# A change to a kernel

A Trainium2 kernel in raw Bass. Each change is traced through the code before it is run; then its result is given, and at the end why.

## The inputs

From the reference program:

~~~python
D_MODEL = 2048
BATCH = 1
SEQ = 256
DEPTH = 1
HEAD_DIM = 128
N_HEADS = 4
BRANCH_WIDTH = N_HEADS * HEAD_DIM
N_BRANCHES = 4
DIFF_DIM = HEAD_DIM // 2
IDX_HEADS = 16
IDX_DIM = 64
TOPK_MAX = 256
DILATED_CONFIGS = ((128, 1), (512, 4), (2048, 16))
N_BUCKETS = 32
MAX_DISTANCE = 2048
BLOCK_Q = 128
RMS_EPS = 1e-6
N_BIAS_HEADS = 3 * N_HEADS
QKV_COLS = 3 * BRANCH_WIDTH
IN_SIZES = (N_BRANCHES * BRANCH_WIDTH, N_BRANCHES * D_MODEL, QKV_COLS, IDX_HEADS * IDX_DIM,
            IDX_DIM, IDX_HEADS, QKV_COLS, N_HEADS, QKV_COLS, QKV_COLS)
IN_OFFSETS = tuple(int(o) for o in np.cumsum(IN_SIZES)[:-1])
N_IN = int(sum(IN_SIZES))
MIX_WIDTH = D_MODEL
GROUP_WIDTH = MIX_WIDTH // 4
N_HEADS_PER_MIXER = GROUP_WIDTH // HEAD_DIM
CHUNK = 128
SHORT_CONV = 3
CONFORMER_CONV = 31
POOL_WINDOWS = (2, 4, 8, 16)
POOL_GROUP = GROUP_WIDTH // len(POOL_WINDOWS)
D_FF = ((8 * D_MODEL // 3 + 255) // 256) * 256
PLE_DIM = 256
EPS = 1e-6
A_COLS = 2 * GROUP_WIDTH
def setup_inputs(seed=0):
    out = dict(first_inputs(seed))
    for name, value in second_inputs(seed + 1).items():
        if name != "x":
            out[name + "_2"] = value
    return out
def setup_inputs(seed=0):
    import zlib
    import numpy as np
    out = dict(_drawn_inputs(seed))
    spreads = {}
    factors = {'diff_lk1': 5.892,
     'diff_lq2': 6.225,
     'diff_subln_w': 3.534,
     'sgu_ln_g_2': 6.134,
     'sgu_ln_b_2': 33.152,
     'sgu_b_2': 4.474,
     'cf_conv_b_2': 5.005,
     'cf_ln_g_2': 3.726,
     'cf_ln_b_2': 8.0,
     'norm_ple_g_2': 34.9,
     'pool_scale_2': 3.158,
     'norm_ffn_g_2': 3.449}
    for name, (base, spread) in spreads.items():
        noise = np.random.default_rng([zlib.crc32(name.encode()), seed]).standard_normal(out[name].shape)
        drawn = base * np.exp(spread * noise) if base else spread * noise
        out[name] = jnp.asarray(drawn.astype(out[name].dtype))
    for name, factor in factors.items():
        out[name] = (out[name] * factor).astype(out[name].dtype)
    return out
~~~

## The kernel

This version passes the check below. Parts that the changes do not touch are left out, as marked.

~~~python
from contextlib import ExitStack
import numpy as np
import concourse.bass as bass
from concourse import mybir
F32 = mybir.dt.float32
F32R = mybir.dt.float32r
I32 = mybir.dt.int32
ACT = mybir.ActivationFunctionType
ALU = mybir.AluOpType
AX = mybir.AxisListType
NEG = -1.0e30
TAKEN = -3.0e38
# ... lines 13 to 28 left out
def flat(ap):
    return ap.rearrange("p a b -> p (a b)")
# ... lines 31 to 34 left out
        self.number, self.name, self.kind, self.W, self.cols, self.parts = number, name, kind, W, cols, parts
        self.first, self.last = first, first + len(parts) - 1
# ... lines 37 to 39 left out
        self.freed = self.crossed = 0
# ... lines 41 to 52 left out
def plan(A):
# ... lines 54 to 109 left out
    def down(js, turn):
# ... lines 111 to 139 left out
    freed, crossed = {True: 0, False: 0}, 0
    for g in groups:
        freed[g.by_act] += g.kind != "S"
        g.freed = freed[g.by_act]
# ... lines 144 to 149 left out
def fills(units):
    def first(name):
# ... lines 152 to 169 left out
        after, slot = free.pop(0)
# ... lines 171 to 194 left out
def build_hybrid(nc, A, C, out, scratch):
    with ExitStack() as ctx:
        def sem(name):
            return ctx.enter_context(nc.semaphore(name))
        def sb(name, shape, dt=F32, where=None):
            return (where or ctx).enter_context(nc.sbuf_tensor(name, shape, dt))
        hi = [sb(f"hi{i}", [128, UNIT], F32R) for i in range(H)]
        raw, lo = [], []
        for i in range(R):
# ... lines 204 to 209 stand in the diff
        for b in range(4):
            with ExitStack() as here:
                sb(f"below raw in Y{b}", [128, b * UNIT], F32, here) if b else None
                in_raw = sb(f"raw in Y{b}", [128, UNIT], F32, here)
            with ExitStack() as here:
                sb(f"below lo in Y{b}", [128, b * UNIT], F32, here) if b else None
                blocks.append((in_raw, sb(f"lo in Y{b}", [128, UNIT], F32R, here)))
        YHL = sb("YHL", [128, 4, 2, 4, 256], F32R)
        YH, YL = [[YHL[:, b, n, :, :] for b in range(4)] for n in range(2)]
# ... lines 219 to 237 left out
        with ExitStack() as p1:
# ... lines 239 to 242 left out
            YN = sb("YN", [128, 2, 512], F32, p1)
# ... lines 244 to 253 left out
        with ExitStack() as p1:
            GSFH = sb("GSFH", [128, 4, 4, 128], F32R, p1)
            GSFL = sb("GSFL", [128, 4, 4, 128], F32R, p1)
            GCG = sb("GCG", [128, 1024], F32, p1)
# ... lines 258 to 270 left out
        M, THG = [M0[:, :], M1[:, :], M2[:, :], M3[:, :]], [THG0[:, :], THG1[:, :]]
        with ExitStack() as p2:
            sb("below X", [128, 8192], F32, p2)
            X = sb("X", [128, 2, 2048], F32, p2)
# ... lines 275 to 290 left out
        with ExitStack() as p4:
            S1B = sb("S1B", [128, 512], F32, p4)
            SU3 = sb("SU3", [128, 512], F32, p4)
            CG = sb("CG", [128, 1024], F32, p4)
            THF = sb("THF", [128, 1024], F32, p4)
            HB = sb("HB", [128, 2, 512], F32, p4)
# ... lines 297 to 333 left out
        SUB, lam, pr, s2 = small(1), small(1), small(2), small(2)
# ... lines 335 to 349 left out
        bank_act, bank_dve, crossed = sem("bank_act"), sem("bank_dve"), sem("crossed")
# ... lines 351 to 367 left out
        flip_turned, flip_high, flip_low = sem("flip_turned"), sem("flip_high"), sem("flip_low")
        branch_added, fw_landed = sem("branch_added"), sem("fw_landed")
        xr_landed = [sem(f"xr_landed{i}") for i in range(4)]
        ss1_made, h_made, ss2_made, ss3_made, ss4_made, ss5_made = [sem(n) for n in (
            "ss1_made", "h_made", "ss2_made", "ss3_made", "ss4_made", "ss5_made")]
# ... lines 373 to 381 left out
            "spatial_dotted", "sgu_made", "pool_ready", "pool_dotted")]
        mix_high, mix_low, short_taps = sem("mix_high"), sem("mix_low"), sem("short_taps")
# ... lines 384 to 390 stand in the diff
        half_done, r5_made, scaled_act, scaled_dve, out_stored = [sem(n) for n in (
            "half_done", "r5_made", "scaled_act", "scaled_dve", "out_stored")]
# ... lines 393 to 402 left out
        def block_of(j):
            return j % 2
        def turned(n):
            return n + 1 - sum(m < n for m in MOVES)
# ... lines 407 to 417 stand in the diff
            return g.name[1] + (GATES if g.name[0] == "S" else 0)
        def copied(g, n):
            return sum_copied, 4 * order(g) + {"P1": 1, "P5": 2, "U2": 3, "U3": 4}[n]
        def opened(m, n):
            return gate_made, 2 * m + {"t1": 1, "t0": 2}[n]
        def second_gate(m):
            return up_made, m + 1
        def gates(m, n):
            return gates_ready, 3 * m + {"N2": 1, "N1 t1": 2, "N1 t0": 3}[n]
        def gate(j, n):
            return gate_made, 2 * GATES + 3 * j + {"t1": 1, "t0": 2, "gated": 3}[n]
        def up(j, n):
            return up_made, GATES + 3 * j + {"t0": 1, "t1": 2, "hidden": 3}[n]
# ... lines 431 to 438 left out
        def quarter(g, name):
            n = g.banks[name]
            c = slice(512 * (n % 2), 512 * (n % 2) + 512)
# ... lines 442 to 445 left out
        def halves(g):
            name, n = g.name
# ... lines 448 to 454 stand in the diff
        ATTEND = {s + i: (b, i) for b, s, n in ((0, 32, 6), (1, 43, 6), (2, 59, 11), (3, 75, 6)) for i in range(n)}
        OUT, MIXERS, OUT2 = [named[n].first for n in (("out", 0), ("cf", 0), ("out2", 0))]
        EARLY = (MIXERS + 26, MIXERS + 29, MIXERS + 30)
        ATTENDED = {38: 0, 49: 1, 72: 2, 81: 3}
# ... lines 459 to 474 stand in the diff
        TAPS = [(j, c) for j in range(31) for c in range(2)]
        CONV = {MIXERS + 7 + 9 * h + i: (h, TAPS[2 + CHUNK * i if i else 0:2 + CHUNK * i + CHUNK]) for h in range(2) for i in range(9)}
# ... lines 477 to 494 left out
        def cols(f):
            return X[:, :, 512 * f:512 * f + 512]
        def scale_cols(gcol, f):
            return [VC[:, gcol + 4 * f + k:gcol + 4 * f + k + 1] for k in range(4)]
        outv = out[0].rearrange("(t p) n -> p t n", p=128)
        xv = A["x"][0].rearrange("(t p) n -> p t n", p=128)
        def sync_program(e):
# ... lines 502 to 521 left out
            for t in range(2):
                for f in (3, 2):
                    fs = slice(512 * f, 512 * f + 512)
                    e.wait_ge(scaled_dve, 2 * t + 4 - f)
# ... lines 526 to 538 stand in the diff
                             (VR[64:68, :], vec("cf_conv_b_2")), (VR[68:72, :], vec("cf_ln_g_2")),
                             (VR[72:76, :], vec("cf_ln_b_2")), (VR[76:80, :], vec("pool_scale_2")),
# ... lines 541 to 544 left out
                e.dma_start(dst, src).then_inc(vr_landed, 16)
            e.wait_ge(rb_filled, 1)
            e.dma_start(RB[0:32, :], A["rel_bias"]).then_inc(rb_landed, 16)
            for dst, src in ((OH[0:33, :, :], C["c_oh"]), (CM[:, :], C["c_cm"]), (FB, rows(A["fox_b_f"], 4)),
                             (LQ[:, 0:64], rows(A["diff_lq1"], 64)), (LQ[:, 64:128], rows(A["diff_lk1"], 64)),
                             (LQ[:, 128:192], rows(A["diff_lq2"], 64)), (LQ[:, 192:256], rows(A["diff_lk2"], 64))):
                e.dma_start(dst, src).then_inc(oh_landed, 16)
            e.dma_start(FC, C["c_fc"]).then_inc(fc_landed, 16)
            e.wait_ge(bias_made, 1)
            e.dma_start(scratch[0:8, :], G[0:8, 0, :]).then_inc(bias_out, 16)
            e.dma_start(scratch[8:12, :], G[0:4, 1, :]).then_inc(bias_out, 16)
# ... lines 556 to 567 stand in the diff
            e.dma_start(LG[:, 1, :], rows(A["sgu_ln_b_2"], 512)).then_inc(mixers_landed, 16)
            e.dma_start(BS[:, :], rows(A["sgu_b_2"], 512)).then_inc(mixers_landed, 16)
# ... lines 570 to 577 stand in the diff
            def three(dst, A2, B2, first, last):
                e.matmul(dst, A2[0], B2[0], start=first, stop=False, skip_group_check=True)
                e.matmul(dst, A2[0], B2[1], start=False, stop=False, skip_group_check=True)
                return e.matmul(dst, A2[1], B2[0], start=False, stop=last, skip_group_check=True)
            def operand(name, kb):
                if name in ("branch", "out", "out2", "down"):
                    return YH[kb // 4][:, kb % 4, :], YL[kb // 4][:, kb % 4, :]
                if name == "proj":
                    return PH[:, kb, :], PL[:, kb, :]
                return XH[:, kb, :], XL[:, kb, :]
            def await_operand(g, i):
# ... lines 589 to 593 left out
                elif name == "branch":
                    e.wait_ge(flip_low, n // 4 + 1)
                elif name == "out":
                    e.wait_ge(flip_low, MERGED + i + 1)
                elif name in ("cf", "v2", "u2", "zd", "scc", "sch", "bg"):
                    e.wait_ge(flip_low, FIRST + i + 1)
                elif name == "out2":
                    e.wait_ge(mix_low, i + 1)
                elif name == "down":
                    e.wait_ge(flip_low, HIDDEN + n // 4 + i + 1)
                elif name == "proj":
                    e.wait_ge(pt_made, 1)
                else:
                    e.wait_ge(flip_low, THIRD + i + 1)
# ... lines 608 to 616 left out
            def bank_free(g):
                name, n = g.name
                if name == "branch" and n >= 4:
                    m, k = (n - 4) // 2, n % 2
                    if k == 1:
                        e.wait_ge(*opened(m, "t1"))
# ... lines 623 to 626 left out
                if name == "out" and n == 0:
                    e.wait_ge(*opened(GATES - 1, "t0"))
                    e.wait_ge(*gates(GATES - 1, "N1 t1"))
# ... lines 630 to 633 left out
                if name == "down" and n == 0:
                    e.wait_ge(*up(0, "t0"))
                    e.wait_ge(*gate(1, "t1"))
                elif name == "down" and n == 1:
                    e.wait_ge(*up(1, "t0"))
                elif name == "down" and n == 2:
                    e.wait_ge(bank_dve, freed(("down", 0)))
                elif name == "down" and n == 3:
                    e.wait_ge(*gate(1, "t0"))
                    e.wait_ge(*up(1, "t1"))
                elif name == "down" and n < LAST_DOWN:
                    turn, f = divmod(n, 4)
                    if f == 0:
                        e.wait_ge(bank_dve, freed(("down", n - 1)))
                    elif f == 1:
                        e.wait_ge(*gate(turn + 1, "t1"))
                        e.wait_ge(*up(turn + 1, "t0"))
                    elif f == 2:
                        e.wait_ge(*gate(turn + 1, "t0"))
                        e.wait_ge(*up(turn + 1, "t1"))
                    else:
                        e.wait_ge(bank_dve, freed(("down", n - 3)))
                elif name == "down" and n == LAST_DOWN:
                    e.wait_ge(bank_dve, freed(("down", n - 1)))
                elif name == "down" and n == LAST_DOWN + 1:
                    e.wait_ge(*gate(10, "t0"))
                    e.wait_ge(*up(10, "t1"))
# ... lines 661 to 663 left out
            def gates_free(m, name):
# ... lines 665 to 669 left out
                elif name == "C":
                    if m:
                        e.wait_ge(*gates(m - 1, "N1 t1"))
                elif name == "D" and m == 0:
                    e.wait_ge(flip_low, 4)
                elif name == "D":
                    e.wait_ge(bank_dve, freed(("branch", 2 * m + 2)))
            def mixed_free(j, name):
                if name == "A":
                    if j == 0:
                        e.wait_ge(flip_low, SECOND + 1)
# ... lines 681 to 683 left out
                    else:
                        e.wait_ge(bank_dve, freed(("down", 4 * (j - 2) + 1)))
                elif name == "D" and j == 1:
                    e.wait_ge(*gate(0, "t0"))
                elif name == "D" and j:
                    e.wait_ge(bank_dve, freed(("down", 4 * (j - 2) + 2)))
                elif name == "B":
                    if j == 0:
                        e.wait_ge(ss3_made, 4)
                    elif j == 1:
                        e.wait_ge(*gate(0, "t1"))
            def mixed(u):
# ... lines 696 to 701 left out
                t0, t1 = slice(0, 128), slice(128, 256)
# ... lines 703 to 754 left out
            def unit(u):
# ... lines 756 to 780 left out
                for j, (_, kb) in enumerate(part):
                    first = i == 0 and j == 0
# ... lines 783 to 887 left out
            def attend(b, i):
                h = value_of(b, i)
                if h is not None:
                    n, hs = HEAD0[b] + h, slice(128 * h, 128 * h + 128)
                    src, v = h % 2, V2[:, b % 2]
# ... lines 893 to 903 left out
                    e.matmul(OB[:, 0:128], PS[:, src, 256:384], v[:, 0, hs], start=True, stop=True).then_inc(values_dotted, 1)
                turn = turn_of(b, i)
                if turn:
                    h, src = turn
# ... lines 908 to 950 left out
            def merge(f):
                src = M[f].rearrange("p (t n) -> p t n", t=2)
                e.wait_ge(*added(3, f))
                e.wait_ge(flip_low, MERGED + f)
                flip(lambda t, k: src[:, t, 128 * k:128 * k + 128], 1)
            def turn_h(n, f):
                e.wait_ge(flip_low, n)
                flip(lambda t, k: X[:, t, 512 * f + 128 * k:512 * f + 128 * k + 128], 1)
            def spatial():
# ... lines 960 to 962 left out
                e.wait_ge(flip_low, FIRST + 4)
# ... lines 964 to 972 left out
            def side(u):
# ... lines 974 to 994 left out
                if u in ATTENDED and ATTENDED[u] == 3:
                    attended(3)
# ... lines 997 to 1003 stand in the diff
                    e.wait_ge(ss2_made, 4)
                    e.matmul(psB[:, 0, 0:256], ONE, ST[:, 0, :], start=True, stop=True).then_inc(sb_dotted, 1)
# ... lines 1006 to 1026 left out
                if u in TURN2:
                    e.wait_ge(bank_dve, freed(("out2", TURN2[u])))
                    turn_h(SECOND + TURN2[u], TURN2[u])
                if u == P_TURN:
                    ps = psB[:, 1, 0:512].rearrange("p (k t) -> p k t", k=2)
                    e.wait_ge(p_landed, 16)
                    e.wait_ge(flip_low, HIDDEN + 11)
# ... lines 1034 to 1037 left out
                if u in TURNH:
                    j = TURNH[u]
                    e.wait_ge(*up(j, "hidden"))
                    e.wait_ge(flip_low, HIDDEN + j)
                    flip(lambda t, k: HB[:, t, 128 * k:128 * k + 128], 1)
                if u in TURN3:
                    e.wait_ge(bank_dve, freed(("down", LAST_DOWN + TURN3[u])))
# ... lines 1045 to 1062 left out
        def scalar_program(e):
# ... lines 1064 to 1068 left out
            def split(u):
# ... lines 1070 to 1078 left out
                e.activation(hi[u % H][:, 0:m], raw[slot][:, 0:m], ACT.Copy).then_inc(hi_made, 1)
            def first_split(u, ks):
                for k in ks:
                    s = slice(512 * k, 512 * k + 512)
                    e.wait_ge(first_landed[u][k], 16)
                    e.activation(hi[u][:, s], raw[u][:, s], ACT.Copy).then_inc(first_high if k < 3 else hi_made, 1)
            def high(n, dst, pair, scale):
                ps = c4(psB[:, pair, :])
                e.wait_ge(flip_turned, turned(n))
                if isinstance(scale, float):
                    e.activation(dst, ps, ACT.Copy, scale=scale).then_inc(flip_high, 1)
                else:
                    for k in range(4):
# ... lines 1092 to 1099 stand in the diff
                    e.wait_ge(made, f)
                finish(e.activation(JK, src[:, 0, fs], ACT.Square, accum_out=dst[:, f:f + 1]))
                e.activation(JK, src[:, 1, fs], ACT.Square, accum_out=dst[:, 4 + f:5 + f]).then_inc(made, 1)
            def input_squares(half):
                for t in range(2):
# ... lines 1105 to 1108 left out
                    e.activation(flat(YN[:, :, :]), X0[:, t, 1024 * half:1024 * half + 1024], ACT.Square,
                                 accum_out=ssp[:, 2 * t + half:2 * t + half + 1]).then_inc(squares_made, 1)
            def turn_x(f, ks=range(4)):
                for k in ks:
# ... lines 1113 to 1115 left out
                    e.activation(XH[:, c, :], quads[f][:, k, :], ACT.Copy, scale=NW[:, c:c + 1]).then_inc(xh_made, 1)
            def attend(b, i, u):
                h = value_of(b, i)
                if h is not None and b == 2:
                    hs = slice(128 * h, 128 * h + 128)
                    e.wait_ge(values_dotted, HEAD0[b] + h + 1)
                    if h == 0:
                        e.wait_ge(flip_low, 2)
# ... lines 1124 to 1130 left out
                if turn:
# ... lines 1132 to 1136 left out
                    e.activation(PS[:, h % 2, :], PT, ACT.Copy).then_inc(probs_copied, 1)
# ... lines 1138 to 1165 left out
            def part_high(src, block, scale):
                e.activation(YH[block], src, ACT.Copy, scale=scale).then_inc(mix_high, 1)
            def side(u):
# ... lines 1169 to 1178 left out
                if u == 6:
                    e.wait_ge(vec_turned, 1)
                    e.activation(VC[:, :], psB[:, 1, 0:93], ACT.Copy)
                    e.activation(CW[:, :], psB[:, 1, 512:636], ACT.Copy, scale=0.5).then_inc(vec_made, 1)
                    e.wait_ge(rx_spread, 1)
                    e.activation(RX[:, :], psB[:, 0, 0:256], ACT.Copy).then_inc(rx_copied, 1)
                if u == 7:
                    e.wait_ge(bias_dotted, 1)
                    e.activation(G[0:8, 0, :], psB[0:8, 0, 0:384], ACT.Copy)
                    e.activation(G[0:4, 1, :], psB[0:4, 0, 512:896], ACT.Copy).then_inc(bias_made, 1)
                if u == 12:
# ... lines 1190 to 1193 left out
                    e.activation(WI2[:, 1, :], SPREAD[:, 1, 0:16], ACT.Copy, scale=rw[:, 1:2]).then_inc(wi_made, 1)
# ... lines 1195 to 1207 left out
                if u == 26:
                    e.wait_ge(cum_dotted, 1)
                    e.activation(cq, OB[:, 0:8], ACT.Copy).then_inc(cq_made, 1)
                if u in ATTEND:
                    attend(*ATTEND[u], u)
                if u in MOVEDA:
# ... lines 1214 to 1225 stand in the diff
                if u == MIXERS + 2:
                    e.wait_ge(sb_dotted, 1)
                    e.activation(SB[:, :], psB[:, 0, 0:256], ACT.Copy).then_inc(sb_made, 1)
                if u in (MIXERS + 6, MIXERS + 15):
                    h = (u - MIXERS - 6) // 9
                    cs = slice(2 * h, 2 * h + 2)
# ... lines 1232 to 1259 left out
                if u == MIXERS + 26:
                    e.wait_ge(channels_summed, 1)
                    e.activation(ST[:, 0, :], psB[:, 0, 0:256], ACT.Copy, scale=1.0 / 512).then_inc(cm_made, 1)
# ... lines 1263 to 1278 left out
                if u in TURN2:
                    f = TURN2[u]
                    high(SECOND + f, XH[:, 4 * f:4 * f + 4, :], 1, scale_cols(32, f))
# ... lines 1282 to 1287 stand in the diff
                if u in TURN3:
                    f = TURN3[u]
                    high(THIRD + f, XH[:, 4 * f:4 * f + 4, :], 1, scale_cols(48, f))
            def mixed(u):
# ... lines 1292 to 1294 left out
                first, third, gates_sum = (GS1B, GSU3, GCG) if early else (S1B, SU3, CG)
                if role == "a":
# ... lines 1297 to 1301 left out
                    elif j:
                        e.wait_ge(*up(j - 1, "hidden"))
                    else:
                        e.wait_ge(sf_low, 2)
                    e.activation(first[:, :], quarter(g, "A"), ACT.Copy).then_inc(sum_copied, 1)
                elif role == "x":
# ... lines 1308 to 1310 left out
                    elif j:
                        e.wait_ge(*up(j - 1, "hidden"))
                    e.activation(gates_sum[:, 512:1024], quarter(g, "C"), ACT.Copy).then_inc(sum_copied, 1)
                elif role == "f":
                    e.wait_ge(unit_done, u + 1)
                    e.activation(gates_sum[:, 0:512], quarter(g, "A"), ACT.Copy).then_inc(sum_copied, 1)
                elif role == "e":
                    e.wait_ge(unit_done, u + 1)
                    if j and early:
                        e.wait_ge(*opened(j - 1, "t1"))
                    e.activation(third[:, :], quarter(g, "A"), ACT.Copy).then_inc(sum_copied, 1)
                elif role == "p0" and early:
# ... lines 1323 to 1326 left out
                    e.wait_ge(*opened(j, "t1"))
# ... lines 1328 to 1331 left out
                elif role == "p0":
                    e.wait_ge(*gate(j, "t1"))
# ... lines 1334 to 1348 left out
            def post(g):
                name, n = g.name
                ps = bank(g)
                def take(dst):
                    e.wait_ge(unit_done, g.last + 1)
                    e.activation(dst, ps, ACT.Copy).then_inc(bank_act, 1)
                if name == "narrow":
                    e.wait_ge(unit_done, g.last + 1)
                    e.activation(KI[0:84, :], ps[0:84, 0:256], ACT.Copy).then_inc(bank_act, 1)
                elif g.kind == "T2":
# ... lines 1359 to 1362 left out
                    e.activation(halves(g), sums(g)[1], ACT.Copy).then_inc(crossed, 1)
# ... lines 1364 to 1373 left out
                elif name == "v":
# ... lines 1375 to 1378 left out
                    e.activation(V2[:, n % 2, 1, :], ps[:, 512:1024], ACT.Copy, scale=rx[:, 1:2]).then_inc(bank_act, 1)
                elif name == "gate":
                    e.wait_ge(unit_done, g.last + 1)
                    e.wait_ge(flip_low, 3 if n == 0 else 4)
# ... lines 1383 to 1386 left out
                elif name == "out":
# ... lines 1388 to 1391 left out
                    e.wait_ge(h_made, n + 1)
                    squares(n, X, ss2, ss2_made)
                elif name == "v2":
# ... lines 1395 to 1397 left out
                    e.activation(B[:, 0, 512:1024], ps[:, 512:1024], ACT.Copy, scale=sr[:, 1:2]).then_inc(bank_act, 1)
# ... lines 1399 to 1438 left out
            for u in range(n_units):
# ... lines 1440 to 1448 left out
                if u == SUMS:
                    e.wait_ge(sf_sum, 2)
                    e.activation(SFH[:, :, :, :], SS[:, :, :, :], ACT.Copy).then_inc(sf_high, 1)
# ... lines 1452 to 1459 left out
            for m, (t, c, n) in enumerate(LAST):
# ... lines 1461 to 1470 left out
                for f in range(2):
                    fs = slice(512 * f, 512 * f + 512)
                    e.activation(PJ[:, t, fs], PJ[:, t, fs], ACT.Copy, scale=r5[:, t:t + 1]).then_inc(scaled_act, 1)
# ... lines 1474 to 1477 left out
        def vector_program(e):
# ... lines 1479 to 1507 left out
            def split(u):
# ... lines 1509 to 1512 left out
                e.tensor_tensor(lo[slot][:, 0:m], raw[slot][:, 0:m], hi[u % H][:, 0:m].bitcast(F32),
                                ALU.subtract).then_inc(lo_made, 1)
            def mixed(u):
# ... lines 1516 to 1521 left out
                def form(dst, p, q):
# ... lines 1523 to 1525 left out
                    e.tensor_tensor(of[dst], of[p], of[q], ALU.subtract).then_inc(form_made, 1)
# ... lines 1527 to 1541 left out
            def gate_up(u):
# ... lines 1543 to 1546 left out
                if role == "d":
                    e.wait_ge(*copied(g, "U3"))
                    finish(e.tensor_tensor(sums1, sums1, third[:, :], ALU.add))
                    e.wait_ge(unit_done, g.first + STEPS.index("p3") + 1)
                    e.tensor_tensor(sums1, sums1, quarter(g, "D"), ALU.add).then_inc(gate_made, 1)
                elif role == "p0":
                    e.wait_ge(unit_done, g.first + STEPS.index("d") + 1)
# ... lines 1554 to 1559 left out
            def ended(g):
# ... lines 1561 to 1563 left out
                if name == "gs":
                    e.tensor_tensor(GS1B[:, :], GS1B[:, :], quarter(g, "B"), ALU.add).then_inc(up_made, 1)
# ... lines 1566 to 1577 stand in the diff
                finish(e.tensor_tensor(T[:, :, :], XH[:, 0:8, :].bitcast(F32), XL[:, 0:8, :].bitcast(F32), ALU.add))
                e.tensor_tensor(S3, A11, A21, ALU.subtract)
                finish(e.tensor_tensor(S1, A21, A22, ALU.add))
                finish(e.tensor_tensor(S2, S1, A11, ALU.subtract))
                e.tensor_tensor(S4, A12, S2, ALU.subtract).then_inc(sf_sum, 1)
            def forms_low(n):
                F, FH, FL = (GSS, GSFH, GSFL) if n == 1 else (SS, SFH, SFL)
                e.wait_ge(sf_high, n)
                e.tensor_tensor(FL[:, :, :, :], F[:, :, :, :], FH[:, :, :, :].bitcast(F32), ALU.subtract).then_inc(sf_low, 1)
            def low(n, dst, dstH, pair, scale):
                ps, dH = c4(psB[:, pair, :]), dstH.bitcast(F32)
                e.wait_ge(flip_high, n + 1)
                if isinstance(scale, float):
                    e.scalar_tensor_tensor(out=dst, in0=ps, scalar=scale, in1=dH, op0=ALU.mult,
                                           op1=ALU.subtract).then_inc(flip_low, 1)
                else:
                    for k in range(4):
# ... lines 1595 to 1606 stand in the diff
                for q in range(4):
                    x = e.scalar_tensor_tensor(out=to[:, :, q, :], in0=m[:, :, q, :], scalar=scale, in1=h[:, :, q, :],
                                               op0=ALU.mult, op1=ALU.subtract)
                x.then_inc(flip_low, 1)
# ... lines 1611 to 1625 left out
            def first_split(u, ks):
                for k in ks:
# ... lines 1628 to 1632 left out
                    e.tensor_tensor(lo[u][:, s], raw[u][:, s], hi[u][:, s].bitcast(F32),
                                    ALU.subtract).then_inc(first_low if k < 3 else lo_made, 1)
# ... lines 1635 to 1644 left out
            def lambda_dots():
# ... lines 1646 to 1650 left out
                e.tensor_reduce(s2, w, AX.X, ALU.add).then_inc(lam_dot, 1)
# ... lines 1652 to 1675 left out
            def forget_head(h):
# ... lines 1677 to 1683 left out
                e.scalar_tensor_tensor(out=NM[:, h, 256:384], in0=L[i][:, 0:128], scalar=cq[:, h:h + 1],
                                       in1=rev(CM[:, :], 127, 128), op0=ALU.subtract, op1=ALU.subtract).then_inc(nm_made, 1)
            def attend(b, i):
                h = value_of(b, i)
                if h is not None and b != 2:
                    hs, z = slice(128 * h, 128 * h + 128), Z2[:, b % 2]
                    e.wait_ge(values_dotted, HEAD0[b] + h + 1)
                    if h == 0:
                        e.wait_ge(bank_dve, freed(("z", b)))
                        if b:
                            e.wait_ge(flip_low, b)
# ... lines 1695 to 1793 left out
            def part_low(src, block, scale, n):
                e.wait_ge(mix_high, n)
                e.scalar_tensor_tensor(out=YL[block], in0=src, scalar=scale,
                                       in1=YH[block].bitcast(F32), op0=ALU.mult,
                                       op1=ALU.subtract).then_inc(mix_low, 1)
# ... lines 1799 to 1815 left out
            def side(u):
# ... lines 1817 to 1824 left out
                if u == 6:
                    e.wait_ge(vec_made, 1)
                    e.tensor_scalar(SUB, VC[:, 80:81], 0.4, None, ALU.mult).then_inc(sub_made, 1)
# ... lines 1828 to 1846 left out
                if u == 25:
                    finish(e.tensor_scalar(SC[:, :], SC[:, :], -2.0e38, NEG, ALU.is_gt, ALU.mult))
                    e.wait_ge(softlog_made, 1)
                    e.scalar_tensor_tensor(out=ls, in0=FF, scalar=0.0, in1=ex, op0=ALU.min, op1=ALU.subtract).then_inc(ls_made, 1)
# ... lines 1851 to 1859 left out
                if u in ATTENDED and ATTENDED[u] < 3:
                    b = ATTENDED[u]
                    if b == 2:
                        e.wait_ge(diff_scaled, 1)
# ... lines 1864 to 1875 stand in the diff
                    f = MERGE[u]
                    low(MERGED + f, YL[f], YH[f], 1, 0.5)
                if u == MIXERS:
# ... lines 1879 to 1884 stand in the diff
                if u == MIXERS + 5:
                    e.wait_ge(sw_turned, 1)
# ... lines 1887 to 1920 left out
                if u == MIXERS + 26:
                    e.wait_ge(cm_made, 1)
                    e.tensor_tensor(CA[:, :, :], CA[:, :, :], over(ST[:, 0, :], 4), ALU.subtract).then_inc(ca_centered, 1)
# ... lines 1924 to 1956 left out
                if u in TURN2:
                    f = TURN2[u]
                    low(SECOND + f, XL[:, 4 * f:4 * f + 4, :], XH[:, 4 * f:4 * f + 4, :], 1, scale_cols(32, f))
                if u == BEGIN[0] + 3:
# ... lines 1961 to 1965 left out
                    e.tensor_tensor(r2h, hr2, rr_, ALU.mult).then_inc(ffn_scales, 1)
                if u == P_TURN:
# ... lines 1968 to 1973 stand in the diff
                if u in TURN3:
                    f = TURN3[u]
                    low(THIRD + f, XL[:, 4 * f:4 * f + 4, :], XH[:, 4 * f:4 * f + 4, :], 1, scale_cols(48, f))
# ... lines 1977 to 1982 left out
            def post(g):
# ... lines 1984 to 1998 left out
                elif name == "branch":
                    b, f = n // 4, n % 4
                    e.wait_ge(unit_done, g.last + 1)
                    if b == 0:
                        e.wait_ge(bank_act, freed(("gate", f)))
                        if f == 0:
                            e.wait_ge(flip_low, 3)
                        else:
                            e.wait_ge(flip_turned, turned(3))
# ... lines 2008 to 2017 left out
                elif name == "out":
                    e.wait_ge(unit_done, g.last + 1)
                    e.wait_ge(xr_landed[n], 16)
                    e.tensor_tensor(cols(n), cols(n), ps.rearrange("p (t n) -> p t n", t=2), ALU.add).then_inc(bank_dve, 1)
# ... lines 2022 to 2027 stand in the diff
                    e.wait_ge(sb_made, 1)
# ... lines 2029 to 2055 left out
                elif name == "out2":
                    e.wait_ge(unit_done, g.last + 1)
                    for t in range(2):
                        c = slice(512 * n, 512 * n + 512)
# ... lines 2060 to 2070 stand in the diff
                        th = THF[:, 512 * t:512 * t + 512]
                        if t:
# ... lines 2073 to 2076 left out
                        e.scalar_tensor_tensor(out=X[:, t, fs], in0=th, scalar=0.5, in1=X[:, t, fs], op0=ALU.mult,
# ... lines 2078 to 2080 left out
                    finish(e.tensor_tensor(PJ[:, :, fs], cols(n), over(FG[:, fs], 2), ALU.mult))
# ... lines 2082 to 2089 left out
            for u in range(n_units):
# ... lines 2091 to 2099 left out
                if u == GATE_SUMS:
                    e.wait_ge(flip_turned, turned(3))
                    input_forms(GXT, GSS)
                if u == SUMS:
                    e.wait_ge(flip_low, SECOND + 2)
# ... lines 2105 to 2192 left out
~~~

## The check

Each version is built for the chip and then run in the instruction-level simulator with its race detector on. The run must end, and the outputs must be finite and agree with the reference within bounds. A version can fail by a data race, a semaphore race, a deadlock, NaN or inf, wrong values, a read of memory that it has not written, or a refusal by the build. The simulator fills memory that was never written with NaN and refuses most reads of bytes that still belong to an earlier tile.

## Change 1, to the kernel above

~~~diff
--- before.py
+++ after.py
@@ -204,6 +204,8 @@
             with ExitStack() as here:
                 raw.append(sb(f"raw{i}", [128, UNIT], F32, here))
             lo.append(sb(f"lo{i}", [128, UNIT], F32R))
+        with ExitStack() as here:
+            in_X = sb("squares in X", [128, 4, 2, 1024], F32, here)
         XHL = sb("XHL", [128, 16, 2, 256], F32R)
         XH, XL = XHL[:, :, 0, :], XHL[:, :, 1, :]
         blocks = []
@@ -384,7 +386,7 @@
         ffn_scales, p_landed, p_turned, ph_made, pt_made = [sem(n) for n in (
             "ffn_scales", "p_landed", "p_turned", "ph_made", "pt_made")]
         form_made, sf_sum, sf_high, sf_low = [sem(n) for n in ("form_made", "sf_sum", "sf_high", "sf_low")]
-        squares_turned, squares_moved = sem("squares_turned"), sem("squares_moved")
+        squares_turned, squares_moved = sem("squares_turned"), [sem(f"squares_moved{i}") for i in range(2)]
         sum_copied, gate_made, up_made, gates_ready = [sem(n) for n in ("sum_copied", "gate_made", "up_made", "gates_ready")]
         fg_tanh, ple_scale, ple_tanh, ple_sum, fg_landed = [sem(n) for n in (
             "fg_tanh", "ple_scale", "ple_tanh", "ple_sum", "fg_landed")]
@@ -407,11 +409,16 @@
         def squared(n):
             return 2 * MOVES.index(n) + 2
         def landed_square(n):
-            return 256 * (MOVES.index(n) + 1)
+            i = MOVES.index(n)
+            return squares_moved[i % 2], 256 * (i // 2 + 1)
+        def by_squares(x):
+            return x.rearrange("p (r k t c) -> p r k t c", r=4, k=4, t=2)
         def turning(b):
-            return blocks[b][0][:, 1024:2048].rearrange("p (r k t c) -> p r k t c", r=4, k=4, t=2)
+            return by_squares(blocks[b][0][:, 1024:2048])
+        def spare(f):
+            return in_X[:, (3, 2, 3)[f], :, :]
         def moved(x):
-            return flat(x).rearrange("p (q m c) -> p m q c", q=4, m=8)
+            return x.rearrange("p (q m c) -> p m q c", q=4, m=8)
         def ordered(x):
             return x.rearrange("p k (t q c) -> p (k t) q c", t=2, q=4)
         def order(g):
@@ -448,7 +455,7 @@
             dst, n = (QI, n + 1) if name == "qi" else ({"q": QT, "k": KT}[name], n % 2)
             return dst[:, 2 * n:2 * n + 2, :]
         MERGED, FIRST, SECOND, HIDDEN, THIRD = 4, 8, 12, 16, 27
-        MOVES = (0, 1, 2)
+        MOVES = (0, 1, 2, FIRST, FIRST + 1, FIRST + 2, SECOND, SECOND + 1, SECOND + 2) + tuple(HIDDEN + j for j in range(10)) + (THIRD, THIRD + 1)
         HEADS = {13 + 2 * n: range(4 * n, 4 * n + 4) for n in range(4)}
         TOPK = {21 + n: (2 * n, 2 * n + 1) for n in range(4)}
         FORGET = {27 + h: h for h in range(4)}
@@ -459,16 +466,19 @@
         MOVEDA = {42: 0, 53: 1, 76: 2}
         LAST_GATES = named["gs", GATES - 1].first
         MERGE = {LAST_GATES + 3: 0, LAST_GATES + 5: 1, OUT: 2, OUT + 1: 3}
-        TURN1 = {OUT + 6 + 4 * f: f for f in range(4)}
-        TURN2 = {OUT2 + 6 + 4 * f: f for f in range(4)}
+        TURN1 = {OUT + 18: 3}
+        TURN2 = {OUT2 + 18: 3}
         BEGIN = [named["S", j].first for j in range(11)]
         LAST_DOWN = 4 * LAST_TURN
-        TURN3 = {named["down", LAST_DOWN + f].last + 2: f for f in range(4)}
-        TURNH = {named["down", 4 * j - 4].first + 1: j for j in range(1, 11)}
-        TURNH[BEGIN[1] + 3] = 0
+        TURN3 = {named["down", LAST_DOWN + f].last + 6 - f: f for f in (2, 3)}
+        MOVEDX = {OUT + 8 + 4 * f: (FIRST, f, 16) for f in range(3)}
+        MOVEDX.update({OUT2 + 8 + 4 * f: (SECOND, f, 32) for f in range(3)})
+        MOVEDX.update({named["down", LAST_DOWN + f].last + 5: (THIRD, f, 48) for f in range(2)})
+        TURNH = {named["down", LAST_DOWN].first + 1: 10}
+        MOVEDH = {BEGIN[j + 1] + 8: j for j in range(10)}
         ENDED = {g.last + 1: g for g in groups if g.kind == "S"}
         GATE_SUMS = named["gate", 2].first
-        SUMS = OUT2 + 10
+        SUMS = OUT2 + 12
         FORMS_LOW = {GATE_SUMS + 1: 1, SUMS + 1: 2}
         P_TURN = named["down", LAST_DOWN].first + 3
         PLE = named["ple", 0].first
@@ -526,13 +536,15 @@
                     e.dma_start(outv[:, t, fs], PJ[:, t, fs]).then_inc(out_stored, 16)
             e.wait_ge(out_stored, 8 * 16)
         def gpsimd_program(e):
-            def move(n, b, dst):
-                squares, to = turning(b), flat(dst[:, :, :]).rearrange("p (q n) -> p q n", q=4)
+            def move(n, squares, dst):
+                to = dst.rearrange("p (q n) -> p q n", q=4)
                 e.wait_ge(squares_turned, squared(n))
                 for q in range(4):
                     for r in range(4):
                         e.dma_start(to[32 * r:32 * r + 32, q, :],
-                                    squares[32 * q:32 * q + 32, r, :, :, :]).then_inc(squares_moved, 16)
+                                    squares[32 * q:32 * q + 32, r, :, :, :]).then_inc(landed_square(n)[0], 16)
+            def move_x(first, f):
+                move(first + f, by_squares(spare(f)[:, 0, :]), spare(f)[:, 1, :])
             e.wait_ge(unit_done, 1)
             for dst, src in ((VR[0:16, :], vec("norm_w")), (VR[16:32, :], vec("norm_mix_g_2")),
                              (VR[32:48, :], vec("norm_ffn_g_2")), (VR[48:64, :], vec("norm_ple_g_2")),
@@ -556,12 +568,14 @@
             e.wait_ge(bias_out, 32)
             e.dma_start(BT[:, :, :], bass.AP(scratch.tensor, scratch.offset, [[1, 128], [384, 12], [1, 256]])).then_inc(bt_landed, 16)
             for b in range(3):
-                move(b, b, YN)
+                move(b, turning(b), flat(YN[:, :, :]))
             e.wait_ge(flip_turned, turned(MERGED + 3))
             for f in range(4):
                 e.dma_start(cols(f), xv[:, :, 512 * f:512 * f + 512]).then_inc(xr_landed[f], 16)
                 if f == 0:
                     e.dma_start(FW[:, :], rows(A["final_norm_w"], 2048)).then_inc(fw_landed, 16)
+            for f in range(3):
+                move_x(FIRST, f)
             e.wait_ge(unit_done, done(("out", 3)))
             e.wait_ge(srd_made, 1)
             e.dma_start(LG[:, 0, :], rows(A["sgu_ln_g_2"], 512)).then_inc(mixers_landed, 16)
@@ -570,8 +584,14 @@
             e.dma_start(PW[:, :, :], A["pool_w_2"][0].rearrange("g c d -> c g d")).then_inc(mixers_landed, 16)
             e.dma_start(B[:, 1, 0:512].rearrange("p (h s) -> p h s", h=4),
                         A["sgu_w_2"][0].rearrange("h t s -> t h s")).then_inc(mixers_landed, 16)
+            for f in range(3):
+                move_x(SECOND, f)
             e.wait_ge(unit_done, done(("out2", 3)))
             e.dma_start(PP[:, :, :], A["p_2"][0, 0].rearrange("(t p) c -> p t c", p=128)).then_inc(p_landed, 16)
+            for j in range(10):
+                move(HIDDEN + j, turning(block_of(j)), flat(HB[:, :, :]))
+            for f in range(2):
+                move_x(THIRD, f)
             e.wait_ge(unit_done, done(("down", LAST_DOWN + 3)))
             e.dma_start(FG[:, :], rows(A["final_norm_g_2"], 2048)).then_inc(fg_landed, 16)
         def tensor_program(e):
@@ -997,7 +1017,7 @@
                 if u in MERGE:
                     merge(MERGE[u])
                 if u in TURN1:
-                    e.wait_ge(h_made, TURN1[u] + 1)
+                    e.wait_ge(h_made, 4)
                     turn_h(FIRST + TURN1[u], TURN1[u])
                 if u == MIXERS + 2:
                     e.wait_ge(srd_made, 1)
@@ -1092,8 +1112,15 @@
                         x = e.activation(dst[:, k, :], ps[:, k, :], ACT.Copy, scale=scale[k])
                     x.then_inc(flip_high, 1)
             def high_moved(n, dst, src, scale):
-                e.wait_ge(squares_moved, landed_square(n))
-                e.activation(ordered(dst), moved(src[:, :, :]), ACT.Copy, scale=scale).then_inc(flip_high, 1)
+                e.wait_ge(*landed_square(n))
+                if isinstance(scale, list):
+                    for k in range(4):
+                        x = e.activation(dst[:, k, :].rearrange("p (t q c) -> p t q c", t=2, q=4),
+                                         src.rearrange("p (q k t c) -> p k t q c", q=4, k=4, t=2)[:, k, :, :, :],
+                                         ACT.Copy, scale=scale[k])
+                    x.then_inc(flip_high, 1)
+                    return
+                e.activation(ordered(dst), moved(src), ACT.Copy, scale=scale).then_inc(flip_high, 1)
             def squares(f, src, dst, made):
                 fs = slice(512 * f, 512 * f + 512)
                 if f:
@@ -1214,12 +1241,15 @@
                     b = MOVEDA[u]
                     if b == 2:
                         e.wait_ge(sub_made, 1)
-                    high_moved(b, YH[b], YN, SUB if b == 2 else 0.5)
+                    high_moved(b, YH[b], flat(YN[:, :, :]), SUB if b == 2 else 0.5)
                 if u in ATTENDED and ATTENDED[u] == 3:
                     high(3, YH[3], 0, 0.5)
                 if u in MERGE:
                     f = MERGE[u]
                     high(MERGED + f, YH[f], 1, 0.5)
+                if u in MOVEDX:
+                    first, f, g = MOVEDX[u]
+                    high_moved(first + f, XH[:, 4 * f:4 * f + 4, :], spare(f)[:, 1, :], scale_cols(g, f))
                 if u in TURN1:
                     f = TURN1[u]
                     high(FIRST + f, XH[:, 4 * f:4 * f + 4, :], 1, scale_cols(16, f))
@@ -1282,6 +1312,9 @@
                 if u == P_TURN:
                     e.wait_ge(p_turned, 1)
                     e.activation(PH, psB[:, 1, 0:512].rearrange("p (k t) -> p k t", k=2), ACT.Copy).then_inc(ph_made, 1)
+                if u in MOVEDH:
+                    j = MOVEDH[u]
+                    high_moved(HIDDEN + j, YH[block_of(j)], flat(HB[:, :, :]), 1.0)
                 if u in TURNH:
                     j = TURNH[u]
                     high(HIDDEN + j, YH[block_of(j)], 1, 1.0)
@@ -1566,12 +1599,16 @@
                     return
                 e.tensor_tensor(S1B[:, :], S1B[:, :], quarter(g, "B"), ALU.add).then_inc(up_made, 1)
                 e.wait_ge(*gate(j, "gated"))
-                e.wait_ge(flip_turned, turned(HIDDEN + j - 1))
                 e.scalar_tensor_tensor(out=HB[:, 1, :], in0=quarter(g, "A"), scalar=r2h[:, 1:2], in1=CG2, op0=ALU.mult,
                                        op1=ALU.mult).then_inc(up_made, 1)
                 e.wait_ge(*up(j, "t0"))
                 e.scalar_tensor_tensor(out=HB[:, 0, :], in0=S1B[:, :], scalar=r2h[:, 0:1], in1=CG1, op0=ALU.mult,
                                        op1=ALU.mult).then_inc(up_made, 1)
+                if j < 10:
+                    e.wait_ge(*up(j, "t1"))
+                    turn_squares(HB, turning(block_of(j)), 1)
+                    e.wait_ge(*up(j, "hidden"))
+                    turn_squares(HB, turning(block_of(j)), 0)
             def input_forms(T, F):
                 A11, A12, A21, A22 = [T[:, k:k + 4, t:t + 128] for t in (0, 128) for k in (0, 4)]
                 S1, S2, S3, S4 = [F[:, n, :, :] for n in range(4)]
@@ -1595,12 +1632,24 @@
                         x = e.scalar_tensor_tensor(out=dst[:, k, :], in0=ps[:, k, :], scalar=scale[k], in1=dH[:, k, :],
                                                    op0=ALU.mult, op1=ALU.subtract)
                     x.then_inc(flip_low, 1)
-            def turn_squares(src, b, t):
-                e.transpose(turning(b)[:, :, :, t, :].rearrange("p r k c -> p k r c"),
+            def turn_squares(src, to, t):
+                e.transpose(to[:, :, :, t, :].rearrange("p r k c -> p k r c"),
                             src[:, t, :].rearrange("p (k r c) -> p k r c", k=4, r=4)).then_inc(squares_turned, 1)
+            def turn_x_squares(f):
+                for t in range(2):
+                    turn_squares(cols(f), by_squares(spare(f)[:, 0, :]), t)
             def low_moved(n, dst, dstH, src, scale):
-                to, m, h = ordered(dst), moved(src[:, :, :]), ordered(dstH).bitcast(F32)
                 e.wait_ge(flip_high, n + 1)
+                if isinstance(scale, list):
+                    to, h = [x.rearrange("p k (t q c) -> p k t q c", t=2, q=4) for x in (dst, dstH.bitcast(F32))]
+                    m = src.rearrange("p (q k t c) -> p k t q c", q=4, k=4, t=2)
+                    for k in range(4):
+                        for t in range(2):
+                            x = e.scalar_tensor_tensor(out=to[:, k, t, :, :], in0=m[:, k, t, :, :], scalar=scale[k],
+                                                       in1=h[:, k, t, :, :], op0=ALU.mult, op1=ALU.subtract)
+                    x.then_inc(flip_low, 1)
+                    return
+                to, m, h = ordered(dst), moved(src), ordered(dstH).bitcast(F32)
                 if scale is None:
                     e.tensor_tensor(to, m, h, ALU.subtract).then_inc(flip_low, 1)
                     return
@@ -1864,12 +1913,12 @@
                     else:
                         e.wait_ge(heads_read, heads_before(b, 4))
                     for t in range(2):
-                        turn_squares(YN, b, t)
+                        turn_squares(YN, turning(b), t)
                 if u in MOVEDA:
                     b = MOVEDA[u]
                     if b == 2:
                         e.wait_ge(sub_made, 1)
-                    low_moved(b, YL[b], YH[b], YN, SUB if b == 2 else 0.5)
+                    low_moved(b, YL[b], YH[b], flat(YN[:, :, :]), SUB if b == 2 else 0.5)
                 if u in ATTENDED and ATTENDED[u] == 3:
                     low(3, YL[3], YH[3], 0, 0.5)
                 if u in MERGE:
@@ -1879,6 +1928,10 @@
                     mix_scales()
                 if u == MIXERS + 2:
                     e.memset(HP[:, :, 0:30], 0.0)
+                if u in MOVEDX:
+                    first, f, g = MOVEDX[u]
+                    kb = slice(4 * f, 4 * f + 4)
+                    low_moved(first + f, XL[:, kb, :], XH[:, kb, :], spare(f)[:, 1, :], scale_cols(g, f))
                 if u in TURN1:
                     f = TURN1[u]
                     low(FIRST + f, XL[:, 4 * f:4 * f + 4, :], XH[:, 4 * f:4 * f + 4, :], 1, scale_cols(16, f))
@@ -1968,6 +2021,9 @@
                     e.wait_ge(ph_made, 1)
                     e.tensor_tensor(PL, psB[:, 1, 0:512].rearrange("p (k t) -> p k t", k=2), PH.bitcast(F32),
                                     ALU.subtract).then_inc(pt_made, 1)
+                if u in MOVEDH:
+                    j = MOVEDH[u]
+                    low_moved(HIDDEN + j, YL[block_of(j)], YH[block_of(j)], flat(HB[:, :, :]), None)
                 if u in TURNH:
                     j = TURNH[u]
                     low(HIDDEN + j, YL[block_of(j)], YH[block_of(j)], 1, 1.0)
@@ -2022,6 +2078,9 @@
                     e.wait_ge(ss1_made, n + 1)
                     e.wait_ge(fw_landed, 16)
                     e.tensor_tensor(cols(n), cols(n), over(FW[:, 512 * n:512 * n + 512], 2), ALU.mult).then_inc(h_made, 1)
+                    if n < 3:
+                        e.wait_ge(h_made, n + 1)
+                        turn_x_squares(n)
                 elif name == "cf":
                     cs = slice(2 * n, 2 * n + 2)
                     e.wait_ge(unit_done, g.last + 1)
@@ -2060,11 +2119,17 @@
                         x = e.scalar_tensor_tensor(out=X[:, t, c], in0=X[:, t, c], scalar=r1[:, t:t + 1],
                                                    in1=ps[:, 512 * t:512 * t + 512], op0=ALU.mult, op1=ALU.add)
                     x.then_inc(bank_dve, 1)
+                    if n < 3:
+                        e.wait_ge(bank_dve, g.freed)
+                        turn_x_squares(n)
                 elif name == "down":
                     f = n % 4
                     e.wait_ge(unit_done, g.last + 1)
                     e.wait_ge(bank_dve, g.freed - 1)
                     e.tensor_tensor(cols(f), cols(f), ps.rearrange("p (t n) -> p t n", t=2), ALU.add).then_inc(bank_dve, 1)
+                    if n in (LAST_DOWN, LAST_DOWN + 1):
+                        e.wait_ge(bank_dve, g.freed)
+                        turn_x_squares(f)
                 elif name == "ple" and n < 3:
                     fs = slice(512 * n, 512 * n + 512)
                     for t in range(2):
~~~

### Trace

1. The hunks in order.
- `in_X` [128,4,2,1024] F32 is allocated in a closed scope, directly before `XHL`.
- `squares_moved` becomes two semaphores. `landed_square` returns a pair.
- `by_squares` and `spare` are new. `moved` takes a flat view.
- `MOVES` grows from 3 to 21 entries.
- `TURN1`, `TURN2`, `TURN3`, `TURNH` shrink or shift. `MOVEDX` and `MOVEDH` are new. `SUMS` goes to OUT2+12.
- GpSimd `move` takes views, and 18 moves are added.
- PE: `TURN1` waits `h_made` 4.
- ACT: `high_moved` gains a list scale and is called from `MOVEDX` and `MOVEDH`.
- DVE: `ended` loses its `flip_turned` wait and turns HB. `low_moved` gains a list form. Posts of out, out2 and down turn X.

2. Space and overlay. `in_X` holds 4·2·1024 = 8192 words, and `XHL` holds 16·2·256 = 8192. The scope ends first, so they coincide and nothing grows. `in_X[:,k]` covers XHL blocks 4k..4k+3, both high and low. `spare(0)` and `spare(2)` are blocks 12..15, and `spare(1)` is blocks 8..11.

3. Layout. The transpose writes (r k t c) with features on partitions inside each 32-block. The move sends partition group q, index r, to partitions 32r, slot q. Destination word (q k t c) is thus channel 128k+32r+partition, token 128t+32q+c. `dst[:, k, :]` as (t q c) against `src` as (q k t c) -> k t q c agrees. The scale column per k matches `scale_cols`. The low form fixes k and t and leaves p q c, and the HIDDEN form with m=(k t) agrees too. The ACT operands have partition plus three free dims. All are in SBUF.

4. Counts of `turned`. Flips that remain: 3, 4..7, 11, 15, 26, 29, 30. `turned(11)` = 12−6 = 6, the sixth flip. `turned(15)` = 16−9 = 7. `turned(26)` = 27−19 = 8. `turned(29)` = 30−21 = 9, and `turned(30)` = 10. All match.

5. Semaphore pair. A move makes 16 DMAs of 16, i.e. 256. Moves i and i+2 share one semaphore. Can i+2 start before i has landed? For FIRST, move i=5 waits `squared` = 12, made in DVE post(out,2), at unit OUT+11 or later. `low_moved` of f=0 (i=3) stands at OUT+8 and waits `flip_high`, which follows `landed_square`. For HIDDEN, the turn of j+2 follows side BEGIN[j+1]+8. i=19 against 17 and 20 against 18 are covered by BEGIN[9]+8 and BEGIN[10]+8. The top value is 256·11 = 2816. The skill's shared-semaphore hazard is thus kept away.

6. Writes of `in_X` while XH is in use? In out, post(out,0) waits `unit_done`. Matmuls complete in program order (the Trainium skill's TensorE page), so the gate products that read XH are over. In out2 the mixers are over, and in down 36 the S10 units are over. XH[0:8] for `input_forms` is outside blocks 8..15.

7. `spare(2)` over `spare(0)`. Move f=2 writes [3,1] after squares_turned of f=2, which DVE issues after `low_moved` f=0. ACT's read of f=0 ended before it, through `flip_high`. Closed.

8. ACT high f=2 writes XH 8..11, over `spare(1)`, which DVE `low_moved` f=1 reads at OUT+12. `high_moved` has no `flip_low` wait. If DVE runs post(out,2) after side(OUT+12), the landing already implies that read. If it runs post first, ACT's own post(out,3) has `e.wait_ge(h_made, n + 1)` with 4, and DVE gives that after side(OUT+12). With the two loops of one shape, that post precedes ACT side(OUT+16). Closed for FIRST. For SECOND the ACT post of out2 is left out; `ss3_made` 4 suggests the same form. For THIRD the write goes through PE's `turn_h`, which waits `flip_low` THIRD+2. XH 12..15 for f=3 is likewise behind `turn_h`'s wait for FIRST+3 or SECOND+3.

9. RAW on X. Post out waits `h_made` n+1 before the transpose. Post out2 and down wait `bank_dve` at `g.freed`. HB t1 waits `up(j,"t1")` and HB t0 waits `up(j,"hidden")`. Closed.

10. HB without the removed wait. The move overwrites HB, ACT and DVE read it at BEGIN[j+1]+8, and ended(S j+1) rewrites it. Is unit +8 inside S j+1? The forms split 8 k-blocks into a 2×2 scheme: seven products. The other 8 k-blocks times 1024 columns are p0..p3: eleven units. So +8 precedes `ENDED` at +11. `low_moved` follows `flip_high`, so ACT's read is over; DVE's own read is covered by the `e.wait_ge(*gate(j, "gated"))` in `ended`. HB's transposes are over because the move awaited them.

11. `turning(block_of(j))` is YL of block j%2, last read by down turn j−2. The bank wait `freed(("down", 4 * (j - 2) + 1))` shows that turn standing before S j on PE, and the results of S j come later on PE. j=0 is after out2, j=1 likewise. `low_moved` writes YL only after landing. Whether `fills` still puts weights in blocks 0 and 1 at BEGIN[1], three units before the old write, is left out. D0 uses block 0 soon after.

12. Deadlock at the schedule points. D_FF is 5632, eleven blocks, so LAST_TURN is 9 and LAST_DOWN 36, two units per group. With D the first of them: hidden 10 flips at D+1, P at D+3, THIRD 0 at D+7, 1 at D+8, flips at D+9 and D+10. `TURNH` old j=10 was down 36 as well, so it is unmoved. If ple 0 starts at D+8, its units i=0..3 need THIRD+1..+4 at D+8..D+11, each supplied no later than the side before. Down turn j needs HIDDEN+j+1, supplied inside S j+1, which precedes it.
For cf, with MIXERS at OUT+16, unit OUT+18 needs FIRST+3, supplied at side OUT+16; OUT+19 needs FIRST+4, flipped at OUT+18.
`SUMS` at OUT2+12 again coincides with f=1 (previously both at OUT2+10), and its wait `flip_low, SECOND + 2` is met by that side.

13. GpSimd queue. The order is moves 0..2, x loads, FIRST moves, mixer loads, SECOND moves, PP, HIDDEN moves, THIRD moves, FG. Every wait concerns earlier work of DVE or PE than the following one. The mixer loads wait for out 3 and `srd_made`, neither of which depends on a later move. Closed.

14. PSUM. The HIDDEN flips in pair 1 only disappear, save j=10. Down's bank waits name `gate` and `up` values explicitly and never the removed flips. `TURN3` f=3 goes from D+9 to D+10. The flip waits `flip_low` of the prior tenant.

15. Weighing. No fault is certain. The riskiest access is ACT's write of XH 8..11 over `spare(1)`, closed by `e.wait_ge(h_made, n + 1)` for FIRST and left open above for SECOND. Next come the hidden `fills` use of the Y blocks. A race would be the form of failure. The forecast is that the version passes.

Verdict before the run: it passes the check (chance of passing: 74 in 100).

### Result

The version passed the check.

## Why change 1 passed

A near version deadlocked:

~~~text
DeadlockException: Deadlock detected!
simulate(): machine quiescent with 30 timeline(s) still parked — deadlock:
  core 0 I-16794: parked on SemWait { wait: SyncWait { sync_type: semaphore, id: 189, ant_name: Some("flip_low"), wait_mode: sem_ge_imm, wait_value: Some(29), wait_reg: None }, receive_overhead_ns: 29 }
  core 0 I-17787: parked on SemWait { wait: SyncWait { sync_type: semaphore, id: 113, ant_name: Some("unit_done"), wait_mode: sem_ge_imm, wait_value: Some(401), wait_reg: None }, receive_overhead_ns: 8 }
[cut]
~~~

From that version to this one:

~~~diff
--- before.py
+++ after.py
@@ -471,5 +471,5 @@
         BEGIN = [named["S", j].first for j in range(11)]
         LAST_DOWN = 4 * LAST_TURN
-        TURN3 = {named["down", LAST_DOWN + f].last + 2: f for f in (2, 3)}
+        TURN3 = {named["down", LAST_DOWN + f].last + 6 - f: f for f in (2, 3)}
         MOVEDX = {OUT + 8 + 4 * f: (FIRST, f, 16) for f in range(3)}
         MOVEDX.update({OUT2 + 8 + 4 * f: (SECOND, f, 32) for f in range(3)})
~~~

`TURN3` is the fragile place. On PE, `turn_h` waits `flip_low` for `THIRD + f`, which is 27 + 2 = 29 for f = 2. Value 29 is the increment of THIRD's block 1, made by DVE's `low_moved` in the `MOVEDX` side at `named["down", LAST_DOWN + f].last + 5` with f = 1. Call the first unit of that down turn D and take two units per group: that side is D+8.

This version puts f = 2 at `.last + 6 - f`, D+9, and f = 3 at D+10, both after D+8. The near version had `.last + 2`, so f = 2 stood at D+7. There PE waits for 29. ACT's `high` for the same flip waits `flip_turned`, which only PE can give, and DVE's `low` waits `flip_high`. None of them reaches side D+8.

The message fits: one instruction is parked on `flip_low` >= 29, and another on `unit_done` 401, likely a later unit that the stopped PE never finishes. The message names no engines and is cut, so the `flip_turned` leg comes from the code. The rule is the code's own: a flip's wait must not stand in the schedule before the side that supplies its value.

The same wait on 29 also keeps ACT's f = 2 write of `XH` blocks 8 to 11 behind DVE's read of `spare(1)`.

On a chip. No chip run of this version is shown, and a pass in the simulator leaves that open.

The trace in hindsight. The forecast was right. Step 12 decided it, placing THIRD 1 at D+8 and the flips at D+9 and D+10, with each ple unit's value supplied by the side before. It did not say that a flip at D+7 would wait for 29; step 8 quoted that wait only as protection against a race. Step 15 ranked the `spare(1)` overwrite as riskiest, while the near version broke on flip order.

Steps 10 and 12 inferred eleven units per S group and ple's start from left-out lines. Step 8 left SECOND open, and step 11 left open the use of the Y blocks by `fills`. The clean run settles both for the simulator only.

To carry over. When some blocks of an in-order flip sequence move to a later DMA-fed side, compare the schedule unit of every remaining flip with the unit that supplies its `flip_low` value, and check that no engine parks at the earlier one.
